# A change to a kernel

A Trainium2 kernel in raw Bass. Each change is traced through the code before it is run; then its result is given, and at the end why.

## The inputs

From the reference program:

~~~python
D_MODEL = 1024
BATCH = 1
SEQ = 1024
DEPTH = 1
DEC_BATCH = 8
DEC_SEQ = 8
PAST_LEN = 8192
PAGE_SIZE = 128
D_MIX = D_MODEL
D_S5 = D_MIX // 2
D_LRU = D_MIX - D_S5
S5_GROUP = 16
S5_GROUPS = D_S5 // S5_GROUP
S5_STATE = 64
LRU_HEADS = 8
LRU_HEAD_DIM = D_LRU // LRU_HEADS
CONV_W = 4
LRU_C = 8.0
N_MEM = 256
XA_HEADS = 4
XA_HEAD_DIM = D_MODEL // XA_HEADS
N_EXPERT_GROUPS = 4
EXPERTS_PER_GROUP = 8
N_EXPERTS = N_EXPERT_GROUPS * EXPERTS_PER_GROUP
TOP_K_IN_GROUP = 2
D_FF_EXPERT = D_MODEL // 4
EPS = 1e-6
kernel_name = "hymba_s5_rglru_hiermoe_step"
~~~

The reference program's inputs, by name, type and shape:

~~~text
x_prompt: float32 [1, 1024, 1024]
x_sample: float32 [8, 8, 1024]
mem_prompt: float32 [1, 256, 1024]
cache_mem_k: float32 [1, 8, 256, 4, 256]
cache_mem_v: float32 [1, 8, 256, 4, 256]
state_s5_re: float32 [1, 8, 32, 64]
state_s5_im: float32 [1, 8, 32, 64]
state_lru_h: float32 [1, 8, 512]
state_lru_conv: float32 [1, 8, 3, 512]
g_mix: float32 [1, 1024]
w_in: float32 [1, 1024, 1536]
s5_lam_re: float32 [1, 32, 64]
s5_lam_im: float32 [1, 32, 64]
s5_log_dt: float32 [1, 32]
s5_b_re: float32 [1, 32, 64, 16]
s5_b_im: float32 [1, 32, 64, 16]
s5_c_re: float32 [1, 32, 16, 64]
s5_c_im: float32 [1, 32, 16, 64]
s5_d: float32 [1, 32, 16]
s5_w_glu: float32 [1, 512, 512]
s5_b_glu: float32 [1, 512]
lru_conv_w: float32 [1, 4, 512]
lru_conv_b: float32 [1, 512]
lru_w_a: float32 [1, 8, 64, 64]
lru_b_a: float32 [1, 8, 64]
lru_w_x: float32 [1, 8, 64, 64]
lru_b_x: float32 [1, 8, 64]
lru_lam: float32 [1, 512]
w_out: float32 [1, 1024, 1024]
g_xa: float32 [1, 1024]
g_mem: float32 [1, 1024]
xa_w_q: float32 [1, 1024, 1024]
xa_w_k: float32 [1, 1024, 1024]
xa_w_v: float32 [1, 1024, 1024]
xa_w_o: float32 [1, 1024, 1024]
g_moe: float32 [1, 1024]
moe_w_group: float32 [1, 1024, 4]
moe_w_expert: float32 [1, 1024, 32]
moe_w_gate: float32 [1, 32, 1024, 256]
moe_w_up: float32 [1, 32, 1024, 256]
moe_w_down: float32 [1, 32, 256, 1024]
g_final: float32 [1024]
~~~

## The kernel

This version passes the check below. Parts that the changes do not touch are left out, as marked.

~~~python
import math
from contextlib import ExitStack
import concourse.bass as bass
from concourse import mybir
D = 1024
P = 128
KD = D // P
SEQ = 1024
NB, DS = 8, 8
TOK = SEQ + NB * DS
NT = (TOK + P - 1) // P
ROWS = [min(P, TOK - i * P) for i in range(NT)]
CHUNKS = [(0, 368), (368, 360), (728, 360)]
# ... lines 14 to 18 left out
CK = SEQ // L
CS = CK + NB
NM = 256
MT = NM // P
XH, XD = 4, 256
# ... lines 24 to 34 left out
        ("lru_conv_w", 16), ("lru_conv_b", 4), ("lru_b_a", 4), ("lru_b_x", 4), ("lru_lam", 4),
        ("state_lru_h", 32)]
COL, _at = {}, 0
for _n, _k in VECS:
    COL[_n] = _at
    _at += _k
NVEC = _at
# ... lines 42 to 48 stand in the diff
ht_full htm_ok d_full ya_ok yd_done y_st0 y_st1 x_go xw_in xg_in xt_full xt_free xgu_full xsilu_ok xprod_ok
xht_full xhtm_ok xd_full xya_ok xyd_ok xy_st f_in0 f_in1 f_in2 gf_in f_sum f_std f_out f_st0 f_st1 f_st2
fin_x"""
def hybrid_layer(nc, I, O, W):
    f32, i32, u32 = mybir.dt.float32, mybir.dt.int32, mybir.dt.uint32
    ALU, ACT, AX = mybir.AluOpType, mybir.ActivationFunctionType, mybir.AxisListType
    MUL, ADD, SUB = ALU.mult, ALU.add, ALU.subtract
    ctx = ExitStack()
    with ctx:
        def sb(name, shape, dt=f32):
            return ctx.enter_context(nc.sbuf_tensor(name, shape, dt))
        sem = {n: ctx.enter_context(nc.semaphore(n)) for n in SEMS.split()}
        bank = [ctx.enter_context(nc.psum_tensor(f"bank{b}", [P, 512], f32)) for b in range(8)]
        ident = sb("ident", [P, P])
        par = sb("par", [P, 232])
        convst = par[:, 136:232].rearrange("p (s k c) -> p s k c", s=NB, k=3)
        rstd = sb("rstd", [P, 12])
        ssq = sb("ssq", [P, 12])
        m4sp, m8sp, spt = sb("m4sp", [P, 4]), sb("m8sp", [P, 4]), sb("spt", [P, 24])
        zero1 = sb("zero1", [P, 2])
        warm = sb("warm", [P, 1])
        sp7 = sb("sp7", [P, 7, GP])
        pw = sb("pw", [P, 2, L + 1, GP])
        h0t = sb("h0t", [P, 2, NB, GP])
        fin = sb("fin", [P, 2, NB, GP])
        finp = sb("finp", [P, 2, GP])
        lh = sb("lh", [P, 1 + NB, CT])
        lc = sb("lc", [P, 1 + NB, 3, CT])
        rank_a = sb("arena", [P, 50960])
        def reg(at, *shape):
            n = 1
            for s in shape:
                n *= s
            ap = rank_a[:, at:at + n]
            if len(shape) == 1:
                return ap
            names = "abcdef"[:len(shape)]
            return ap.rearrange(f"p ({' '.join(names)}) -> p {' '.join(names)}", **dict(zip(names, shape)))
        R_KT, R_V, R_HT, R_UT, R_GL, R_XL = 0, 2048, 4096, 12800, 17152, 21504
# ... lines 88 to 97 left out
        KQ = 256
# ... lines 99 to 134 left out
        TP, TA, MA, MD = (0, 1), (6, 7), (2, 3), (4, 5)
# ... lines 136 to 141 left out
        ptmp2 = sb('ptmp2', [P, 96])
        rot = [rot1, rot2]
        def tile_fills(n):
            return 2 * (n + 1)
        HT_READY = [tile_fills((c0 + w - 1) // P) for c0, w in CHUNKS]
        G_TP0 = tile_fills(NT - 1) + 4
        TP_MEM = G_TP0 + 8
        TP_K = TP_MEM + 2 * MT
        def kv_fills(q):
            return 58 + 10 * (q // 2) + 2 * (q % 2) + MT
# ... lines 152 to 161 stand in the diff
        wout = reg(R_HT, KD, D)
        h2 = reg(50960 - KD * TOK, KD, TOK)
        wq = reg(R_E2, KD, D)
        wo = reg(R_UT, KD, D)
        qq = ht
        xns = [reg(R_E2 + 8192 + D * s, D) for s in range(2)]
# ... lines 168 to 174 stand in the diff
        probs = [reg(R_E2 + 2048 + NM * s, NM) for s in range(2)]
        pts = reg(R_E2 + 2560, MT, P)
        smx, srs = sb("smx", [P, 16]), sb("srs", [P, 16])
        wr = sb("wr", [P, KD, NG + NE])
        wcomb = sb("wcomb", [P, NT, 2])
        idxg, idxs = sb("idxg", [P, 48], u32), sb("idxs", [P, 48], u32)
        gcol = sb("gcol", [P, 2], u32)
        ctl = sb("ctl", [1, 24], i32)
        gmp = sb("gmp", [P, KD])
        ones, tri, iota = (reg(R_UT + KD * D + P * j, P) for j in range(3))
        val = reg(R_UT + KD * D + 3 * P, NT, 2)
        lg = reg(12288, NT, NG + NE)
        R_M = 50960 - KD * TOK
        xgt = [reg(R_M + 1024 * s, KD, P) for s in range(2)]
# ... lines 189 to 203 left out
        gu = [reg(a, 2, KD, FF) for a in (0, 4096, 8192, R_UT, R_UT + 4096)]
        dn = [reg(R_E2 + 2048 * s, 2, D) for s in range(4)]
        xg = [reg(R_E2 + 8192 + D * s, D) for s in range(3)]
# ... lines 207 to 213 left out
        def _(sp):
            def load_x(n):
                if n >= XR:
                    sp.wait_ge(sem["tp_full"], tile_fills(n - XR))
                sp.dma_start(xst[n % XR][0:ROWS[n], :], I["x"][n * P:n * P + ROWS[n], :]).then_inc(sem[f"x_in{n % XR}"], 16)
            def load_win(slot, c0):
                sp.dma_start(win[slot][:, :, :], I["w_in"][:, c0:c0 + 512].rearrange("(k p) n -> p k n", p=P)).then_inc(sem[f"win_in{slot}"], 16)
            for n in range(3):
                load_x(n)
            sp.dma_start(cstin[0:NB * 3 * CT, :], I["state_lru_conv"]).then_inc(sem["par_in"], 16)
# ... lines 224 to 234 left out
            sp.wait_ge(sem["ma_free"], MA_U)
            sp.dma_start(W["u"].rearrange("(k p) t -> p k t", p=P), ut[:, :, :]).then_inc(sem["u_out"], 16)
            sp.wait_ge(sem["ma_full"], MA_U)
# ... lines 238 to 250 left out
            sp.wait_ge(sem["tp_full"], TP_MEM + 2 * MT)
# ... lines 252 to 262 left out
            sp.wait_ge(sem["ylru_ok"], 3)
            sp.wait_ge(sem["tp_full"], TP_K + 4)
# ... lines 265 to 267 left out
            sp.wait_ge(sem["ma_full"], MA_KV)
            sp.dma_start(wout[:, :, :], I["w_out"].rearrange("(k p) n -> p k n", p=P)).then_inc(sem["wout_in"], 16)
            sp.wait_ge(sem["ma_full"], MA_KV + 12)
            sp.dma_start(xres[0:ROWS[8], 8, :], I["x"][SEQ:TOK, :]).then_inc(sem["x_res2"], 16)
            sp.wait_ge(sem["small_ok"], 2)
            ends = xl_t
            sp.dma_start(O["lru_h_p"], ends[0:4, 0:P]).then_inc(sem["small_out"], 16)
            sp.dma_start(O["lru_h_s"], ends[4:36, 0:P]).then_inc(sem["small_out"], 16)
            sp.dma_start(O["lru_c_p"], ends[0:12, P:2 * P]).then_inc(sem["small_out"], 16)
            sp.dma_start(O["lru_c_s"], ends[12:108, P:2 * P]).then_inc(sem["small_out"], 16)
            sp.wait_ge(sem["small_ok"], 3)
            for ri in range(2):
                sp.dma_start(O["s5_s"][ri], s5_t[:, ri, :]).then_inc(sem["small_out"], 16)
                sp.dma_start(O["s5_p"][ri], s5_t[0:GP, 2 + ri, :]).then_inc(sem["small_out"], 16)
            sp.wait_ge(sem["small_out"], 128)
            sp.wait_ge(sem["ys5_ok"], 3 * CT)
            sp.dma_start(wq[:, :, :], I["w_q"].rearrange("(k p) n -> p k n", p=P)).then_inc(sem["wq_in"], 16)
            sp.dma_start(wr[:, :, 0:NG], I["w_group"].rearrange("(p k) n -> p k n", p=P)).then_inc(sem["wr_in"], 16)
            sp.dma_start(wr[:, :, NG:], I["w_expert"].rearrange("(p k) n -> p k n", p=P)).then_inc(sem["wr_in"], 16)
            sp.dma_start(gmp[:, :], I["g_moe"].rearrange("a (b k) -> (a b) k", k=KD)).then_inc(sem["gmp_in"], 16)
            sp.wait_ge(sem["md_full"], 2 * NT)
            for b in range(NB):
                slot = CSLOT[b]
# ... lines 291 to 302 stand in the diff
                    return I[w][e].rearrange(f"({order}) n -> p k n", p=P)
                return I[w][bass.ds(e, 1)].rearrange(f"e ({order}) n -> p (e k) n", p=P)
            def load_gu(e, slot, s):
                for h, w in enumerate(("w_gate", "w_up")):
# ... lines 307 to 314 stand in the diff
                load_dn(e, e, sem[f"dn_in{e}"])
            for i in range(NT):
                sp.wait_ge(sem["xn2_ok"], NT + i + 1)
                sp.dma_start(W["xn"][i * P:i * P + ROWS[i], :], xns[i % 2][0:ROWS[i], :]).then_inc(sem[f"xn2_st{i % 2}"], 16)
            sp.wait_ge(sem["md_full"], 4 * NT)
            load_gu(3, 3, sem["gu_in3"])
# ... lines 321 to 342 left out
            for i in range(NT + 2):
                if i < NT:
                    r = ROWS[i]
# ... lines 346 to 349 left out
                if i >= 2:
# ... lines 351 to 353 left out
                    sp.dma_start(dst, fo[o % 3][0:ROWS[o], :]).then_inc(sem[f"f_st{o % 3}"], 16)
# ... lines 355 to 357 left out
        def _(pool):
            nc.gpsimd.memset(ident[:, :], 0.0).then_inc(sem["pool_own"], 1)
# ... lines 360 to 372 left out
            pool.wait_ge(sem["par_ok"], 1)
# ... lines 374 to 377 left out
            pool.wait_ge(sem["ma_full"], MA_S)
            nc.gpsimd.memset(tmat[:, :, :], 0.0).then_inc(sem["t_zero"], 1)
            pool.wait_ge(sem["end_ok"], 1)
            for m in range(MT):
                pool.dma_start(memr[m][:, :], I["mem"][m * P:m * P + P, :]).then_inc(sem[f"m_in{m}"], 16)
            def load_kv(q):
                src = I["wk"] if q < 4 else I["wv"]
                c0 = KQ * (q % 4)
                pool.dma_start(wkv[q % 3][:, :, :], src[:, c0:c0 + KQ].rearrange("(k p) n -> p k n", p=P)).then_inc(sem[f"wkv_in{q % 3}"], 16)
            def store_k(h):
                pool.wait_ge(sem["ma_free"], kv_fills(2 * h + 1))
                pool.dma_start(O["mem_k"][:, 512 * h:512 * h + 512].rearrange("(m p) d -> p m d", p=P), kst[h][:, :, :]).then_inc(sem["mk_out"], 16)
            pool.wait_ge(sem["ma_full"], MA_G)
            for q in range(3):
                load_kv(q)
            for q in range(3, 8):
                pool.wait_ge(sem["ma_full"], kv_fills(q - 3))
# ... lines 395 to 399 left out
            pool.wait_ge(sem["ma_free"], MA_KV)
            pool.dma_start(O["mem_v"].rearrange("(m p) d -> p m d", p=P), vv[:, :, :]).then_inc(sem["kv_out"], 16)
            pool.wait_ge(sem["md_full"], 2 * NT)
            nc.gpsimd.memset(ones[:, :], 1.0).then_inc(sem["pool_own"], 1)
            nc.gpsimd.memset(tri[:, :], 1.0).then_inc(sem["pool_own"], 1)
            nc.gpsimd.iota(iota[:, :], pattern=[[1, P]], base=0, channel_multiplier=0, allow_small_or_imprecise_dtypes=True).then_inc(sem["pool_own"], 1)
            nc.gpsimd.iota(val[:, :, :], pattern=[[P, NT], [TOK, 2]], base=1, channel_multiplier=1, allow_small_or_imprecise_dtypes=True).then_inc(sem["pool_own"], 1)
            pool.wait_ge(sem["pool_own"], 8)
            nc.gpsimd.affine_select(out=tri[:, :], in_=tri[:, :], compare_op=ALU.is_gt, fill=0.0, base=0, pattern=[[1, P]],
                                    channel_multiplier=-1).then_inc(sem["pool_own"], 1)
# ... lines 410 to 416 stand in the diff
            pool.wait_ge(sem["xn2_st1"], 64)
            for b in range(XGB):
                nc.gpsimd.memset(xg[b][:, :], 0.0).then_inc(sem["xg_clear"], 1)
            pool.wait_ge(sem["xg_clear"], XGB)
            pool.wait_ge(sem["idx_ok"], 1)
            def fetch(slot, b, done):
                nc.gpsimd.indirect_dma_start(out=xg[b][:, :], out_offset=None, in_=W["xn"],
                                             in_offset=bass.IndirectOffsetOnAxis(ap=idxg[:, slot:slot + 1], axis=0),
                                             bounds_check=TOK - 1, oob_is_err=False).then_inc(sem[done], 16)
            def store(slot, b, done):
                nc.gpsimd.indirect_dma_start(out=W["moe"], out_offset=bass.IndirectOffsetOnAxis(ap=idxs[:, slot:slot + 1], axis=0),
# ... lines 428 to 455 left out
        def _(pe):
            tp, ta, ma, md = Count(), Count(), Count(), Count()
            def claim(ring, count, free):
                n, size = count.next(), len(ring)
                if n >= size:
                    pe.wait_ge(sem[free], n - size + 1)
                return bank[ring[n % size]]
            pe.wait_ge(sem["ident_ok"], 1)
            def tile_t(src, r):
                for hf in range(2):
# ... lines 466 to 469 left out
                    last.then_inc(sem["tp_full"], 1)
# ... lines 471 to 473 left out
            def memory(q):
                pe.wait_ge(sem[f"wkv_in{q % 3}"], 16 * (q // 3 + 1))
                for m in range(MT):
# ... lines 477 to 479 left out
                    last.then_inc(sem["ma_full"], 1)
            def key_t(h):
                pe.wait_ge(sem["ma_free"], kv_fills(2 * h + 1))
                for m in range(MT):
# ... lines 484 to 486 left out
                    last.then_inc(sem["tp_full"], 1)
            def project(g, slot, fills, ci, between=None):
                pe.wait_ge(sem[f"win_in{slot}"], fills * 16)
                c0, w = CHUNKS[ci]
                if g == 0:
                    pe.wait_ge(sem["tp_free"], HT_READY[ci])
                for m in range(CT):
# ... lines 494 to 496 left out
                    last.then_inc(sem["ma_full"], 1)
                    if between is not None:
                        between(m)
            def gnat_t(h, q):
# ... lines 501 to 505 left out
                last.then_inc(sem["tp_full"], 1)
# ... lines 507 to 516 left out
            nc.tensor.transpose(b[:, 136:232], cstin[0:96, :], ident[0:96, 0:96]).then_inc(sem["par_full"], 1)
# ... lines 518 to 529 left out
            last.then_inc(sem["tp_full"], 1)
            pe.wait_ge(sem["bnat_in"], 16 * 18)
            for ri in range(2):
# ... lines 533 to 535 left out
                last.then_inc(sem["tp_full"], 1)
# ... lines 537 to 540 left out
            last.then_inc(sem["tp_full"], 1)
# ... lines 542 to 556 left out
            pe.wait_ge(sem["tp_free"], G_TP0 + 8)
            for gp in range(GP):
# ... lines 559 to 563 left out
                last.then_inc(sem["ma_full"], 1)
# ... lines 565 to 570 left out
            def gates(c):
                if c == 0:
                    pe.wait_ge(sem["gate_w_in"], 64)
                    pe.wait_ge(sem["xc_ok"], CT)
                for a in range(2):
                    for c0, w in CHUNKS:
                        b = claim(MA, ma, "ma_free")
                        nc.tensor.matmul(b[:, 0:w], wab[:, a, c, :], xc[:, c, c0:c0 + w], start=True, stop=True).then_inc(sem["ma_full"], 1)
            mem_t(0)
            pe.wait_ge(sem["hs_ok"], 1)
            pe.wait_ge(sem["t_in"], 16 * L)
            for gp in range(GP):
                if gp == GP // 2:
                    mem_t(1)
                bl = [claim(TAY, ta, "ta_free") for l in range(2)]
# ... lines 586 to 593 left out
            pe.wait_ge(sem["tp_free"], TP_MEM + 2 * MT)
# ... lines 595 to 601 left out
            for c in range(CT):
                pe.wait_ge(sem["yg_ok"], c + 1)
            for t0, t1 in TSPLIT:
                for m in range(CT):
                    b = claim(MA, ma, "ma_free")
                    for k in range(CT):
                        last = nc.tensor.matmul(b[:, 0:(t1 - t0) * CS], wglu[:, k, m * P:m * P + P], yd[:, k, t0 * CS:t1 * CS], start=k == 0, stop=k == CT - 1)
                    last.then_inc(sem["ma_full"], 1)
            pe.wait_ge(sem["lru_ends"], 1)
            b = claim(TP, tp, "tp_free")
            nc.tensor.transpose(b[0:36, 0:P], lh[:, :, :].rearrange("p s c -> p (s c)"), ident[:, :])
            nc.tensor.transpose(b[0:108, P:2 * P], lc[:, :, :, :].rearrange("p s k c -> p (s k c)"), ident[:, :]).then_inc(sem["tp_full"], 1)
            b = claim(TP, tp, "tp_free")
            for ri in range(2):
                nc.tensor.transpose(b[:, ri * P:ri * P + P], fin[:, ri, :, :].rearrange("p s g -> p (s g)"), ident[:, :])
            for ri in range(2):
                last = nc.tensor.transpose(b[0:GP, (2 + ri) * P:(3 + ri) * P], finp[:, ri, :], ident[:, :])
            last.then_inc(sem["tp_full"], 1)
            def resid(i, lhs, w):
                if i == 0:
                    pe.wait_ge(sem[w[1]], w[2])
                for nh in range(2):
                    b = claim(MD, md, "md_free")
                    for k in range(KD):
                        last = nc.tensor.matmul(b[0:ROWS[i], :], lhs(k, i), w[0][:, k, nh * 512:nh * 512 + 512], start=k == 0, stop=k == KD - 1)
                    last.then_inc(sem["md_full"], 1)
            def norm2_t(i, done):
                pe.wait_ge(sem["xn2_ok"], done + i + 1)
                r = ROWS[i]
                for hf in range(2):
                    b = claim(TP, tp, "tp_free")
                    for k in range(4):
                        c = (hf * 4 + k) * P
                        last = nc.tensor.transpose(b[:, k * P:k * P + r], xns[i % 2][0:r, c:c + P], ident[0:r, 0:r])
                    last.then_inc(sem["tp_full"], 1)
            def query(ci):
                c0, w = CHUNKS[ci]
                for m in range(KD):
                    b = claim(MA, ma, "ma_free")
                    for k in range(KD):
                        last = nc.tensor.matmul(b[:, 0:w], wq[:, k, m * P:m * P + P], h2[:, k, c0:c0 + w], start=k == 0, stop=k == KD - 1)
                    last.then_inc(sem["ma_full"], 1)
            pe.wait_ge(sem["ys5_ok"], 3 * CT)
            pe.wait_ge(sem["ylru_ok"], CT)
            for i in range(NT):
                resid(i, lambda k, i: (ut if k < CT else gl)[:, k % CT, i * P:i * P + ROWS[i]], (wout, "wout_in", 16))
# ... lines 648 to 650 left out
            pe.wait_ge(sem["tp_free"], TP_XA + 2 * 3)
            query(0)
            norm2_t(8, 0)
            pe.wait_ge(sem["tp_free"], TP_XA + 2 * 6)
            query(1)
            pe.wait_ge(sem["tp_free"], TP_XA + 18)
            query(2)
            def scores(s):
                c, h = s // XH, s % XH
                if s == 0:
                    pe.wait_ge(sem["ma_free"], MA_Q)
                for j in range(2):
                    b = claim(TA, ta, "ta_free")
                    for t in range(2):
                        c0 = c * 512 + (j * 2 + t) * P
                        for d in range(2):
                            last = nc.tensor.matmul(b[:, t * NM:t * NM + NM], qq[:, 2 * h + d, c0:c0 + P], kt[:, 2 * h + d, :], start=d == 0, stop=d == 1)
                    last.then_inc(sem["ta_full"], 1)
            def cache_t(s):
                slot = CSLOT[s]
                pe.wait_ge(sem[f"cache_in{slot}"], 32 * (CSLOT[:s].count(slot) + 1))
                for m in range(MT):
                    for hf in range(2):
                        b = claim(TP, tp, "tp_free")
                        for k in range(4):
                            c = (hf * 4 + k) * P
                            last = nc.tensor.transpose(b[:, k * P:k * P + P], cache[slot][:, 0, m, c:c + P], ident[:, :])
                        last.then_inc(sem["tp_full"], 1)
                return tp.n + 1
            def sample_scores(s, ktb_n):
                pe.wait_ge(sem["tp_free"], ktb_n)
                b = claim(TA, ta, "ta_free")
                q0 = SEQ + 32 * (s // 4)
                for h in range(XH):
                    for d in range(2):
                        last = nc.tensor.matmul(b[32 * h:32 * h + 32, 0:NM], qq[:, 2 * h + d, q0:q0 + 32], ktb[:, 2 * h + d, :], start=d == 0, stop=d == 1)
                last.then_inc(sem["ta_full"], 1)
            def sample_pt(s):
                pe.wait_ge(sem["spn_ok"], s + 1)
                b = claim(TP, tp, "tp_free")
                for m in range(MT):
                    last = nc.tensor.transpose(b[:, m * P:m * P + P], probs[s % 2][:, m * P:m * P + P], ident[:, :])
                last.then_inc(sem["tp_full"], 1)
# ... lines 694 to 705 stand in the diff
                    pe.wait_ge(sem["pn_ok"], 2 * s + j + 1)
                    b = claim(TP, tp, "tp_free")
                    for t in range(2):
                        for m in range(MT):
                            last = nc.tensor.transpose(b[:, (t * 2 + m) * P:(t * 2 + m + 1) * P], prob[s % 2][:, 2 * j + t, m * P:m * P + P], ident[:, :])
                    last.then_inc(sem["tp_full"], 1)
                ptr_n = tp.n + 1
# ... lines 713 to 718 stand in the diff
                h = s % XH
                for d in range(2):
                    b = claim(MA, ma, "ma_free")
                    for m in range(MT):
                        last = nc.tensor.matmul(b[:, :], vv[:, m, h * XD + d * P:h * XD + d * P + P], ptr[:, m, :], start=m == 0, stop=m == MT - 1)
                    last.then_inc(sem["ma_full"], 1)
                if s >= 1:
                    sample_pv(s - 1, pts_n)
                sample_scores(s, ktb_n)
            sample_pv(NB - 1, sample_pt(NB - 1))
            def router(i):
                if i == 0:
                    pe.wait_ge(sem["wr_in"], 32)
                pe.wait_ge(sem["tp_free"], TP_M + 2 * i + 2)
                b = claim(MA, ma, "ma_free")
# ... lines 734 to 742 stand in the diff
                    router(i - 2)
            norm2_t(8, NT)
            router(7)
            router(8)
            pe.wait_ge(sem["a_ok"], 1)
            b = claim(MD, md, "md_free")
            nc.tensor.matmul(b[:, 0:NE], tri[:, :], aa[:, 0, :], start=True, stop=True)
# ... lines 750 to 753 left out
            b = claim(MD, md, "md_free")
# ... lines 755 to 759 left out
            def rows_t(b, xb, ready, need, full, free):
                pe.wait_ge(sem[ready], need)
                for hf in range(2):
                    if free is not None:
                        pe.wait_ge(sem["t_free"], free + hf)
                    for k in range(4):
                        c = (hf * 4 + k) * P
                        last = nc.tensor.transpose(bank[hf][:, k * P:k * P + P], xg[xb][:, c:c + P], ident[:, :])
                    last.then_inc(sem[full], 1)
            def experts(j):
                return range(4 * j // 3, (4 * j + 3) // 3 + 1)
            def gate_up(j):
                for e in experts(j):
                    pe.wait_ge(sem[f"gu_in{e % GUB}"], (e // GUB + 1) * 32)
                for k in range(KD):
# ... lines 775 to 779 left out
            def prod_t(b, full):
                for k in range(2):
                    last = nc.tensor.transpose(bank[6 + b % 2][:, k * P:k * P + P], hpr[b % 2][:, k * P:k * P + P], ident[:, :])
                last.then_inc(sem[full], 1)
# ... lines 784 to 793 left out
            pe.wait_ge(sem["md_free"], 38)
# ... lines 795 to 829 left out
        def _(act):
            own = Count()
            ma, ta = Count(), Count()
# ... lines 833 to 844 left out
            def drain(ring, count, full, out, w, func, free, **kw):
                n = count.next()
                act.wait_ge(sem[full], n + 1)
                nc.scalar.activation(out, bank[ring[n % 2]][0:out.shape[0], 0:w] if isinstance(w, int) else w(bank[ring[n % 2]]), func, **kw).then_inc(sem[free], 1)
            def drain_u(ci, m):
                c0, w = CHUNKS[ci]
                drain(MA, ma, "ma_full", ut[:, m, :].rearrange("p (t k) -> p t k", t=L)[:, :, c0 // L:(c0 + w) // L],
                      lambda bk: bk[:, 0:w].rearrange("p (k t) -> p t k", t=L), ACT.Copy, "ma_free")
            def drain_x(ci, m):
                c0, w = CHUNKS[ci]
                if c0 + w <= SEQ:
                    drain(MA, ma, "ma_full", xl[:, m, 3 + c0:3 + c0 + w], w, ACT.Copy, "ma_free")
                else:
                    wp = SEQ - c0
                    act.wait_ge(sem["ma_full"], ma.n + 2)
                    link(nc.scalar.activation(xl[:, m, 3 + c0:3 + SEQ], bank[MA[(ma.n + 1) % 2]][:, 0:wp], ACT.Copy))
                    drain(MA, ma, "ma_full", xl[:, m, 3 + SEQ:].rearrange("p (s t) -> p s t", s=NB)[:, :, 3:],
# ... lines 862 to 866 left out
            act.wait_ge(sem["par_ok"], 2)
            nc.scalar.activation(spt[:, 4:8], spt[:, 0:4], ACT.Exp, scale=-1.0).then_inc(sem["spx_ok"], 1)
# ... lines 869 to 882 left out
            act.wait_ge(sem["tp_full"], tile_fills(NT - 1))
# ... lines 884 to 887 left out
            act.wait_ge(sem["tp_full"], G_TP0 + 8)
            act.wait_ge(sem["h_ok"], 1)
            for q in range(4):
                for l in range(2):
                    n = ta.next()
                    act.wait_ge(sem["ta_full"], n + 1)
                    nc.scalar.activation(klag[0:GC, q * 4:q * 4 + 4, l, :], bank[TAY[n % 4]][0:GC, :].rearrange("p (j n) -> p j n", j=4), ACT.Copy).then_inc(sem["ta_free"], 1)
# ... lines 895 to 897 left out
            for gp in range(GP):
                drain(MA, ma, "ma_full", st[:, :, gp, :], lambda bk: bk[:, 0:2 * CS].rearrange("p (r k) -> p r k", r=2), ACT.Copy, "ma_free")
# ... lines 900 to 906 left out
            for ci, (c0, w) in enumerate(CHUNKS):
                for m in range(CT):
                    drain(MA, ma, "ma_full", gl[:, m, c0:c0 + w], w, ACT.Gelu_apprx_tanh, "ma_free")
# ... lines 910 to 912 left out
            def lru_gates(c):
                tr, ti, ts_ = lru_w[c % 2]
                if c >= 2:
                    act.wait_ge(sem["ylru_ok"], c - 1)
                for a, dst in enumerate((tr, ti)):
                    for c0, w in CHUNKS:
                        bias = par[:, COL[("lru_b_a", "lru_b_x")[a]] + c:][:, 0:1]
                        drain(MA, ma, "ma_full", dst[:, c0:c0 + w], w, ACT.Sigmoid, "ma_free", bias=bias)
                act.wait_ge(sem["ma_free"], ma.n + 1)
                link(nc.scalar.activation(ts_[:, :], tr[:, :], ACT.Tanh, scale=m4sp[:, c:c + 1]))
                nc.scalar.activation(tr[:, :], tr[:, :], ACT.Exp, scale=m8sp[:, c:c + 1]).then_inc(sem["te_ok"], 1)
            def lru_root(c):
                ts_ = lru_w[c % 2][2]
                act.wait_ge(sem["sqrt_arg"], c + 1)
                nc.scalar.activation(ts_[:, :], ts_[:, :], ACT.Sqrt, scale=-1.0).then_inc(sem["sq_ok"], 1)
            def drain_kv(q):
                for m in range(MT):
                    dst = kst[q // 2][:, m, KQ * (q % 2):KQ * (q % 2) + KQ] if q < 4 else vv[:, m, KQ * (q - 4):KQ * (q - 4) + KQ]
                    drain(MA, ma, "ma_full", dst, KQ, ACT.Copy, "ma_free")
            for g in range(GRP):
                n = ta.next()
                act.wait_ge(sem["ta_full"], n + 1)
                nc.scalar.activation(uch[:, g, :], bank[TAY[n % 4]][:, 0:CS], ACT.Copy).then_inc(sem["ta_free"], 1)
            act.wait_ge(sem["spx_ok"], 2)
            for c in range(CT):
                lru_gates(c)
                drain_kv(2 * c)
                if c == 3:
                    for k in range(CT):
                        act.wait_ge(sem["ydc_ok"], k + 1)
                        nc.scalar.activation(yd[:, k, :], yd[:, k, :], ACT.Gelu_apprx_tanh).then_inc(sem["yg_ok"], 1)
                lru_root(c)
                drain_kv(2 * c + 1)
            for j, (t0, t1) in enumerate(TSPLIT):
                for m in range(CT):
# ... lines 948 to 950 left out
                    drain(MA, ma, "ma_full", sig[i % 2][:, 0:(t1 - t0) * CS], (t1 - t0) * CS, ACT.Sigmoid, "ma_free",
                          bias=par[:, COL["s5_b_glu"] + m:COL["s5_b_glu"] + m + 1])
            def square2(i, done, squares_):
                r = ROWS[i]
                act.wait_ge(sem["md_free"], 2 * done + 2 * i + 2)
# ... lines 956 to 959 left out
            for c0, w in CHUNKS:
                for m in range(KD):
                    drain(MA, ma, "ma_full", qq[:, m, c0:c0 + w], w, ACT.Copy, "ma_free")
            def exps(s):
                for j in range(2):
                    act.wait_ge(sem["mx_ok"], 2 * s + j + 1)
                    if s >= 2 and j == 0:
                        act.wait_ge(sem["tp_full"], TP_P + 2 + (7 * (s - 2) - 1 if s > 2 else 0))
                    n = ta.next()
                    for t in range(2):
                        q_ = (2 * s + j) % 4 * 2 + t
                        ins = nc.scalar.activation(prob[s % 2][:, 2 * j + t, :], bank[TA[n % 2]][:, t * NM:t * NM + NM], ACT.Exp,
                                                   scale=XD ** -0.5, bias=smx[:, q_:q_ + 1], accum_out=srs[:, q_:q_ + 1])
# ... lines 973 to 994 stand in the diff
                    square2(i, NT, squares3)
                if i >= 2:
                    drain(MA, ma, "ma_full", lg[0:ROWS[i - 2], i - 2, :], NG + NE, ACT.Copy, "ma_free")
            act.wait_ge(sem["lg_ok"], 1)
            nc.scalar.activation(g8[:, :, 4:8], g8[:, :, 0:4], ACT.Exp).then_inc(sem["gexp_ok"], 1)
            act.wait_ge(sem["edif_ok"], 1)
            nc.scalar.activation(cm(1)[:, 0:NT], cm(0)[:, 0:NT], ACT.Exp).then_inc(sem["eexp_ok"], 1)
            def silu(b, done):
                nc.scalar.activation(hsil[b % 2][:, :], bank[2 + b % 2][:, 0:FF], ACT.Silu).then_inc(sem[done], 1)
            def prod_copy(b, done):
                nc.scalar.activation(htr[b % 2][:, :, :].rearrange("p k t -> p (k t)"), bank[6 + b % 2][:, 0:FF], ACT.Copy).then_inc(sem[done], 1)
            def y_first(b, done):
                nc.scalar.activation(yst[b % 2][:, 0:512], bank[4][:, :], ACT.Copy).then_inc(sem[done], 1)
# ... lines 1008 to 1038 left out
        def _(dve):
            own = Count()
            tp, md = Count(), Count()
# ... lines 1042 to 1051 left out
            def full():
                n = tp.next()
                dve.wait_ge(sem["tp_full"], n + 1)
                return bank[TP[n % 2]]
            def params():
                dve.wait_ge(sem["par_full"], 1)
                b = bank[TAY[0]]
                V.tensor_copy(par[:, 0:NVEC], b[:, 0:NVEC]).then_inc(sem["par_cp"], 1)
                V.tensor_copy(par[:, 136:232], b[:, 136:232]).then_inc(sem["par_cp"], 1)
                dve.wait_ge(sem["par_cp"], 2)
                lam = par[:, COL["lru_lam"]:COL["lru_lam"] + 4]
                V.tensor_scalar(spt[:, 20:24], lam, -1.0, 0.0, MUL, ALU.max).then_inc(sem["par_ok"], 1)
                V.scalar_tensor_tensor(spt[:, 0:4], lam, -1.0, lam, MUL, ALU.max).then_inc(sem["par_ok"], 1)
# ... lines 1065 to 1069 left out
            def gain(cols, r, out_cols):
                for hf in range(2):
                    b = full()
                    V.tensor_tensor(out_cols(hf), b[:, :].rearrange("p (k t) -> p k t", k=4)[:, :, 0:r],
                                    cols[:, 4 * hf:4 * hf + 4].unsqueeze(2).to_broadcast([P, 4, r]), MUL).then_inc(sem["tp_free"], 1)
# ... lines 1075 to 1085 left out
            def softplus():
                dve.wait_ge(sem["spx_ok"], 1)
# ... lines 1088 to 1099 left out
                V.tensor_scalar(m8sp[:, :], acc, -8.0, None, MUL).then_inc(sem["spx_ok"], 1)
# ... lines 1101 to 1141 left out
            V.tensor_copy(sp7[:, :, :], b[:, 0:7 * GP].rearrange("p (j g) -> p j g", j=7)).then_inc(sem["tp_free"], 1)
            dve.wait_ge(sem["tp_free"], tp.n + 1)
            for ri in range(2):
# ... lines 1145 to 1147 left out
                V.tensor_copy(cnat[64:128, ri, :, :], bv[64:128, :, 1, :]).then_inc(sem["tp_free"], 1)
            b = full()
            V.tensor_copy(h0t[:, :, :, :], b[:, 0:256].rearrange("p (r s g) -> p r s g", r=2, s=NB)).then_inc(sem["tp_free"], 1)
            dve.wait_ge(sem["tp_free"], tp.n + 1)
# ... lines 1152 to 1172 left out
            def conv(cs):
                dve.wait_ge(sem["ma_free"], MA_X)
                xs = [xl[:, c, 3 + SEQ:].rearrange("p (s t) -> p s t", s=NB) for c in range(CT)]
                for c in cs:
# ... lines 1177 to 1187 left out
                    V.tensor_copy(spt[:, 0:1], spt[:, 0:1]).then_inc(sem["xc_ok"], 1)
                    dve.wait_ge(sem["xc_ok"], c + 1)
            def phases():
# ... lines 1191 to 1203 left out
                V.tensor_copy(spt[:, 0:1], spt[:, 0:1]).then_inc(sem["small_ok"], 1)
            for h in range(GP // GH):
# ... lines 1206 to 1209 left out
                if h == 1:
                    dve.wait_ge(sem["tp_full"], G_TP0 + 4)
# ... lines 1212 to 1217 left out
                for f in range(4):
                    b = full()
                    gp = h * GH + 2 * f
                    V.tensor_copy(gmat[:, gp:gp + 2, :, :].rearrange("p g r n -> p (g r n)"), b[:, :]).then_inc(sem["tp_free"], 1)
            softplus()
            phases()
            dve.wait_ge(sem["ma_free"], MA_S)
# ... lines 1225 to 1240 left out
            V.tensor_copy(finp[:, :, :], st[:, :, :, CK - 1]).then_inc(sem["end_ok"], 1)
            dve.wait_ge(sem["end_ok"], 1)
            link(V.tensor_copy(st[:, 0, :, CK - 1:CS - 1], h0t[:, 0, :, :].rearrange("p s g -> p g s")),
                 V.tensor_copy(st[:, 1, :, CK - 1:CS - 1], h0t[:, 1, :, :].rearrange("p s g -> p g s")))
            V.tensor_copy(spt[:, 0:1], spt[:, 0:1]).then_inc(sem["hs_ok"], 1)
# ... lines 1246 to 1255 left out
            def key_cols(h):
                for m in range(MT):
                    b = full()
                    V.tensor_copy(kt[:, 4 * h:4 * h + 4, m * P:m * P + P], b[:, :].rearrange("p (k t) -> p k t", k=4)).then_inc(sem["tp_free"], 1)
            for c in range(CT):
                if c in (1, 2):
                    key_cols(c - 1)
                if c == 3:
                    for k in range(CT):
# ... lines 1265 to 1268 left out
                        V.scalar_tensor_tensor(yd[:, k, :], ut[:, k, :], par[:, COL["s5_d"] + k:COL["s5_d"] + k + 1], yd[:, k, :], MUL, ADD).then_inc(sem["ydc_ok"], 1)
                xcc = xc[:, c, :]
                tr, ti, ts_ = lru_w[c % 2]
                dve.wait_ge(sem["te_ok"], c + 1)
# ... lines 1273 to 1275 left out
                V.scalar_tensor_tensor(ti[:, :], ts_[:, :], 1.0, tr[:, :], ADD, MUL).then_inc(sem["sqrt_arg"], 1)
                dve.wait_ge(sem["sq_ok"], c + 1)
# ... lines 1278 to 1286 left out
                if c == 0:
                    dve.wait_ge(sem["ma_free"], MA_G)
                V.tensor_tensor(gl[:, c, :], gl[:, c, :], xcc, MUL).then_inc(sem["ylru_ok"], 1)
            V.tensor_copy(spt[:, 0:1], spt[:, 0:1]).then_inc(sem["lru_ends"], 1)
            dve.wait_ge(sem["yg_ok"], CT)
            for j, (t0, t1) in enumerate(TSPLIT):
                for m in range(CT):
                    i = j * CT + m
                    dve.wait_ge(sem["ma_free"], MA_KV + i + 1)
# ... lines 1296 to 1301 left out
            V.tensor_copy(xl_t[0:108, P:2 * P], b[0:108, P:2 * P]).then_inc(sem["tp_free"], 1)
            dve.wait_ge(sem["tp_free"], tp.n + 1)
            V.tensor_copy(spt[:, 0:1], spt[:, 0:1]).then_inc(sem["small_ok"], 1)
            b = full()
            link(V.tensor_copy(s5_t[:, 0:2, :], b[:, 0:2 * P].rearrange("p (j n) -> p j n", j=2)))
            V.tensor_copy(s5_t[0:GP, 2:4, :], b[0:GP, 2 * P:].rearrange("p (j n) -> p j n", j=2)).then_inc(sem["tp_free"], 1)
            dve.wait_ge(sem["tp_free"], tp.n + 1)
            V.tensor_copy(spt[:, 0:1], spt[:, 0:1]).then_inc(sem["small_ok"], 1)
            def resid(i, done):
                r = ROWS[i]
                if done == 0:
                    dve.wait_ge(sem[f"x_res{i // 4}"], 16)
                for nh in range(2):
                    n = md.next()
                    dve.wait_ge(sem["md_full"], n + 1)
                    xs_ = xres[0:r, i, nh * 512:nh * 512 + 512]
                    V.tensor_tensor(xs_, xs_, bank[MD[n % 2]][0:r, :], ADD).then_inc(sem["md_free"], 1)
                dve.wait_ge(sem["sq2_ok"], done + i + 1)
                link(V.reciprocal(rstd[0:r, i:i + 1], rstd[0:r, i:i + 1]))
                if i >= 2:
                    dve.wait_ge(sem["tp_full"], (TP_M if done else TP_XA) + 2 * (i - 1))
                    if done:
                        dve.wait_ge(sem[f"xn2_st{i % 2}"], 16 * (i // 2))
                if done:
                    V.tensor_scalar(xns[i % 2][0:r, :].rearrange("p (k q) -> p q k", k=KD), xres[0:r, i, :].rearrange("p (q k) -> p q k", k=KD),
                                    rstd[0:r, i:i + 1], None, MUL).then_inc(sem["xn2_ok"], 1)
                else:
                    V.tensor_scalar(xns[i % 2][0:r, :], xres[0:r, i, :], rstd[0:r, i:i + 1], None, MUL).then_inc(sem["xn2_ok"], 1)
            def gain2(i, cols):
                gain(cols, ROWS[i], lambda hf: h2[:, 4 * hf:4 * hf + 4, i * P:i * P + ROWS[i]])
            for i in range(NT):
                resid(i, 0)
# ... lines 1334 to 1338 left out
            def maxima(s):
                fills = []
                for j in range(2):
# ... lines 1342 to 1345 left out
                    link(V.tensor_reduce(smx[:, q_:q_ + 2], bank[TA[n % 2]][:, :].rearrange("p (t m) -> p t m", t=2), AX.X, ALU.max))
                    V.tensor_scalar(smx[:, q_:q_ + 2], smx[:, q_:q_ + 2], -(XD ** -0.5), None, MUL).then_inc(sem["mx_ok"], 1)
                return fills
            def shares(s, fills):
                for j in range(2):
# ... lines 1351 to 1354 left out
                    V.tensor_tensor(pj, pj, srs[:, q_:q_ + 2].unsqueeze(2).to_broadcast([P, 2, NM]), MUL).then_inc(sem["pn_ok"], 1)
            def cache_k():
                for m in range(MT):
                    for hf in range(2):
                        b = full()
                        V.tensor_copy(ktb[:, 4 * hf:4 * hf + 4, m * P:m * P + P], b[:, :].rearrange("p (k t) -> p k t", k=4)).then_inc(sem["tp_free"], 1)
# ... lines 1361 to 1366 stand in the diff
                    b = full()
                    V.tensor_copy(ptr[:, :, j * 256:j * 256 + 256].rearrange("p m (t c) -> p t m c", t=2),
                                  b[:, :].rearrange("p (t m c) -> p t m c", t=2, m=2)).then_inc(sem["tp_free"], 1)
# ... lines 1370 to 1375 stand in the diff
                n = taf.next()
                dve.wait_ge(sem["ta_full"], n + 1)
                link(V.tensor_reduce(mx_, bank[TA[n % 2]][:, 0:NM], AX.X, ALU.max))
# ... lines 1379 to 1389 stand in the diff
            dve.wait_ge(sem["ma_free"], MA_R)
            dve.wait_ge(sem["ma_full"], MA_R)
            NEG = -3.0e38
            link(V.memset(g8[:, :, :], NEG))
            link(V.tensor_copy(g8[:, :, 0:4], lg[:, :, 0:NG]))
            link(*[V.max(m8[:, i, :], g8[:, i, :]) for i in range(NT)])
# ... lines 1396 to 1413 left out
            link(V.memset(oh[ROWS[8]:P, NT - 1, :, :], 0.0))
# ... lines 1415 to 1420 left out
            link(V.tensor_reduce(pgs, g8[:, :, 4:8], AX.X, ADD))
# ... lines 1422 to 1431 left out
            V.tensor_copy(cnt[:, 0, :], b[:, NT * NE:NT * NE + NE]).then_inc(sem["md_free"], 1)
            dve.wait_ge(sem["md_free"], n + 1)
# ... lines 1434 to 1462 left out
            V.tensor_scalar(v_, b[:, 0:48], 1.0, None, SUB).then_inc(sem["md_free"], 1)
            dve.wait_ge(sem["md_free"], 38)
# ... lines 1465 to 1481 left out
            def product(b, done):
                V.tensor_tensor(hpr[b % 2][:, :], hsil[b % 2][:, :], bank[2 + b % 2][:, FF:2 * FF], MUL).then_inc(sem[done], 1)
            def y_second(b, done):
                V.tensor_copy(yst[b % 2][:, 512:1024], bank[5][:, :]).then_inc(sem[done], 1)
# ... lines 1486 to 1543 left out
    I = {"x": dram_in("x", _np.concatenate([a["x_prompt"].reshape(SEQ, D), a["x_sample"].reshape(NB * DS, D)])),
         "mem": dram_in("mem", a["mem_prompt"].reshape(NM, D)),
         "wk": dram_in("wk", a["xa_w_k"][0]), "wv": dram_in("wv", a["xa_w_v"][0]), "w_in": dram_in("w_in", a["w_in"][0]),
         "w_glu": dram_in("w_glu", a["s5_w_glu"][0]),
         "lam_re": dram_in("lam_re", a["s5_lam_re"].reshape(GP, P)), "lam_im": dram_in("lam_im", a["s5_lam_im"].reshape(GP, P)),
         "log_dt": dram_in("log_dt", a["s5_log_dt"].reshape(GP, 2)),
# ... lines 1550 to 1559 left out
        I[name] = dram_in(name, a[name].reshape(rows, P))
    for key, name in (("w_a", "lru_w_a"), ("w_x", "lru_w_x")):
        v = dram_in(name, a[name].reshape(CT, 2, 64, 64))
        I[key] = [v[:, h, :, :].rearrange("c i j -> i c j") for h in range(2)]
# ... lines 1564 to 1576 left out
~~~

## The check

Each version is built for the chip and then run in the instruction-level simulator with its race detector on. The run must end, and the outputs must be finite and agree with the reference within bounds. A version can fail by a data race, a semaphore race, a deadlock, NaN or inf, wrong values, a read of memory that it has not written, or a refusal by the build. The simulator fills memory that was never written with NaN and refuses most reads of bytes that still belong to an earlier tile. The race detector takes semaphore waits and drains, with what follows from them, as order. Queue order serves between TensorE's matmuls and transposes, except in the row-tile case below; on another engine it does not order a compute instruction's write after an earlier compute instruction's read, whatever the distance. It also counts as data races, when nothing orders them, two engines on one PSUM bank and 32-partition quadrant, reads included; two matmuls from different row tiles of one tiling mode into one bank and quadrant; and two Pool instructions in which different Q7 cores both read or both write the same 16 partitions, the cores being counted from each operand's start partition. A wait on an engine's compute instruction covers its earlier compute instructions. Most reads of SBUF or PSUM bytes last written under another tensor's name are refused, padding included.

## Change 1, to the kernel above

~~~diff
--- before.py
+++ after.py
@@ -42,7 +42,7 @@
 SEMS = """x_in0 x_in1 x_in2 x_in3 m_in0 m_in1 par_in lam_in bnat_in state_in gate_w_in win_in0 win_in1 wkv_in0 wkv_in1
 wkv_in2 glu_in u_out u_in y_out0 y_out1 y_in0 y_in1 mk_out mm_ok mstd_ok klag_out t_in tp_full tp_free ta_full ta_free ma_full ma_free md_full md_free act_own
 dve_own pool_own ident_ok std_ok xn_ok dt_ok ang_ok trig_ok scal_ok gnat_ok h_ok klag_ok wab_zero t_zero
-small_ok par_ok par_full par_cp spx_ok xc_ok te_ok sqrt_arg sq_ok ylru_ok end_ok hs_ok ydc_ok yg_ok lru_ends kv_out small_out
+small_ok par_ok par_full par_cp spx_ok xc_ok te_ok sqrt_arg sq_ok ylru_ok end_ok hs_ok spv_full spo_ok msk_ok ydc_ok yg_ok lru_ends kv_out small_out
 ut_in ys5_ok wout_in wq_in wo_in x_res0 x_res1 x_res2 sq2_ok xn2_ok xn2_st0 xn2_st1 mx_ok pn_ok smx_ok
 spn_ok cache_in0 cache_in1 cache_in2 wr_in consts_ok lg_ok gexp_ok edif_ok eexp_ok a_ok r48_ok ro_ok ctl_ok
 idx_ok gu_in0 gu_in1 gu_in2 gu_in3 gu_in4 dn_in0 dn_in1 dn_in2 dn_in3 gmp_in xg_clear xg_in0 xg_in1 xg_in2 t_full t_free gu_full silu_ok prod_ok
@@ -152,10 +152,10 @@
         MA_U, MA_X1, MA_S, MA_X, MA_G, MA_KV = 12, 20, 36, 40, 52, 92
         MA_Q = MA_KV + 12 + 24
         MA_PV = MA_Q
-        MA_R = MA_PV + 16 + NB + NT
+        MA_R = MA_PV + 16 + NT
         TP_XA = TP_K + 4 + 2
         TP_P = TP_XA + 2 * NT
-        TP_M = TP_P + 16 + 5 * NB
+        TP_M = TP_P + 16 + 5 * NB + 2
         Y_TA0 = 8
         R_E2 = R_XL + NT * D
         xres = reg(R_XL, NT, D)
@@ -168,7 +168,9 @@
         squares2, squares3 = reg(R_E2 + 8192 + 2320, D), reg(R_E2 + 6144, D)
         cache = [reg(a, 2, MT, D) for a in (R_UT, R_UT + 4096, R_E2 + 4096)]
         CSLOT = [0, 1, 2, 0, 1, 2, 0, 2]
-        PV_DONE = [MA_PV + 3 * b + 5 for b in range(7)] + [MA_PV + 16 + NB]
+        SPV = (4, 5)
+        spo = reg(R_E2 + 11264, NM)
+        msk = sb("msk", [P, 4])
         prob = [reg(R_E2 + 8192 + 1024 * s, 4, NM) for s in range(2)]
         ptr = reg(R_E2 + 8192 + 2048, MT, 512)
         ktb = reg(R_E2, KD, NM)
@@ -291,12 +293,12 @@
                 if b == 2:
                     sp.wait_ge(sem["ma_full"], MA_Q)
                 if slot in CSLOT[:b]:
-                    sp.wait_ge(sem["ma_full"], PV_DONE[max(o for o in range(b) if CSLOT[o] == slot)])
+                    sp.wait_ge(sem["spv_full"], 1 + max(o for o in range(b) if CSLOT[o] == slot))
                 for j, w in enumerate(("ck", "cv")):
                     sp.dma_start(cache[slot][:, j, :, :], I[w][b * NM:b * NM + NM, :].rearrange("(m p) d -> p m d", p=P)).then_inc(sem[f"cache_in{slot}"], 16)
                 for after, k0 in ((6, 4), (7, 0)):
                     if b == after:
-                        sp.wait_ge(sem["ma_full"], PV_DONE[(4, 6)[after - 6]])
+                        sp.wait_ge(sem["spv_full"], (5, 7)[after - 6])
                         sp.dma_start(wo[:, k0:k0 + 4, :], I["w_o"][k0 * P:k0 * P + 512, :].rearrange("(k p) n -> p k n", p=P)).then_inc(sem["wo_in"], 16)
             def weights(w, e, order):
                 if isinstance(e, int):
@@ -307,8 +309,8 @@
                     sp.dma_start(gu[slot][:, h, :, :], weights(w, e, "p k")).then_inc(s, 16)
             def load_dn(e, slot, s):
                 sp.dma_start(dn[slot][:, :, :], weights("w_down", e, "k p")).then_inc(s, 16)
-            sp.wait_ge(sem["ma_full"], MA_PV + 16 + NB)
-            sp.wait_ge(sem["ma_free"], MA_PV + 16 + NB)
+            sp.wait_ge(sem["spv_full"], NB)
+            sp.wait_ge(sem["ma_free"], MA_PV + 16)
             sp.wait_ge(sem["kv_out"], 16)
             for e in range(3):
                 load_gu(e, e, sem[f"gu_in{e}"])
@@ -410,7 +412,7 @@
             pool.wait_ge(sem["pool_own"], 9)
             nc.gpsimd.memset(val[ROWS[8]:P, NT - 1, :], 0.0).then_inc(sem["pool_own"], 1)
             pool.wait_ge(sem["pool_own"], 10)
-            pool.wait_ge(sem["ma_full"], MA_PV + 16 + NB)
+            pool.wait_ge(sem["spv_full"], NB)
             nc.gpsimd.memset(lg[:, :, :], 0.0).then_inc(sem["consts_ok"], 1)
             pool.wait_ge(sem["ma_full"], MA_R)
             pool.wait_ge(sem["xn2_st0"], 80)
@@ -694,12 +696,20 @@
                 return tp.n + 1
             def sample_pv(s, pts_n):
                 pe.wait_ge(sem["tp_free"], pts_n)
-                b = claim(MA, ma, "ma_free")
-                for k in range(KD):
-                    c0 = 32 * (k // 2) + DS * (s % 4)
-                    for m in range(MT):
-                        last = nc.tensor.matmul(b[:, k * DS:k * DS + DS], cache[CSLOT[s]][:, 1, m, k * P:k * P + P], pts[:, m, c0:c0 + DS], start=m == 0, stop=m == MT - 1)
-                last.then_inc(sem["ma_full"], 1)
+                b = bank[SPV[s // 4]]
+                if s == 0:
+                    pe.wait_ge(sem["md_free"], 2 * NT)
+                for m in range(MT):
+                    for h in range(XH):
+                        last = nc.tensor.matmul(b[32 * h:32 * h + 32, 0:NM], pts[:, m, 32 * h:32 * h + 32], cache[CSLOT[s]][:, 1, m, h * XD:h * XD + XD],
+                                                start=s % 4 == 0 and m == 0, stop=s % 4 == 3 and m == MT - 1)
+                last.then_inc(sem["spv_full"], 1)
+            def group_t(g):
+                pe.wait_ge(sem["spo_ok"], g + 1)
+                b = claim(TP, tp, "tp_free")
+                for d in range(2):
+                    last = nc.tensor.transpose(b[:, d * P:d * P + P], spo[:, d * P:d * P + P], ident[:, :])
+                last.then_inc(sem["tp_full"], 1)
             scores(0)
             for s in range(8):
                 for j in range(2):
@@ -713,6 +723,8 @@
                 ktb_n = cache_t(s)
                 if s >= 1:
                     pts_n = sample_pt(s - 1)
+                if s == 5:
+                    group_t(0)
                 if s + 1 < 8:
                     scores(s + 1)
                 pe.wait_ge(sem["tp_free"], ptr_n)
@@ -734,9 +746,13 @@
                 for k in range(KD):
                     last = nc.tensor.matmul(b[0:ROWS[i], 0:NG + NE], h2[:, k, i * P:i * P + ROWS[i]], wr[:, k, :], start=k == 0, stop=k == KD - 1)
                 last.then_inc(sem["ma_full"], 1)
-            pe.wait_ge(sem["ma_free"], MA_PV + 16 + NB)
+            pe.wait_ge(sem["ma_free"], MA_PV + 16)
             for i in range(NT):
+                if i == 8:
+                    pe.wait_ge(sem["tp_free"], TP_M)
                 resid(i, lambda k, i: h2[:, k, i * P:i * P + ROWS[i]], (wo, "wo_in", 32))
+                if i == 0:
+                    group_t(1)
                 if i >= 1:
                     norm2_t(i - 1, NT)
                 if i >= 2:
@@ -973,22 +989,22 @@
                         if t == 0:
                             link(ins)
                     ins.then_inc(sem["ta_free"], 1)
-            def sample_out(s):
-                drain(MA, ma, "ma_full", h2[:, :, SEQ + DS * s:SEQ + DS * s + DS],
-                      lambda bk: bk[:, 0:KD * DS].rearrange("p (k t) -> p k t", k=KD), ACT.Copy, "ma_free")
+            def group_copy(g):
+                act.wait_ge(sem["spv_full"], 4 * g + 4)
+                nc.scalar.activation(spo[:, :], bank[SPV[g]][:, 0:NM], ACT.Copy).then_inc(sem["spo_ok"], 1)
             exps(0)
             for s in range(8):
                 if s + 1 < 8:
                     exps(s + 1)
                 for d in range(2):
                     drain(MA, ma, "ma_full", h2[:, 2 * (s % XH) + d, 512 * (s // XH):512 * (s // XH) + 512], 512, ACT.Copy, "ma_free")
-                if s >= 1:
-                    sample_out(s - 1)
+                if s == 4:
+                    group_copy(0)
                 act.wait_ge(sem["smx_ok"], s + 1)
                 n = ta.next()
                 nc.scalar.activation(probs[s % 2][:, :], bank[TA[n % 2]][:, 0:NM], ACT.Exp, scale=XD ** -0.5,
                                      bias=smx[:, 8 + s:9 + s], accum_out=srs[:, 8 + s:9 + s]).then_inc(sem["ta_free"], 1)
-            sample_out(NB - 1)
+            group_copy(1)
             act.wait_ge(sem["consts_ok"], 1)
             for i in range(NT + 2):
                 if i < NT:
@@ -1361,6 +1377,12 @@
             def sample_pts():
                 b = full()
                 V.tensor_copy(pts[:, :, :], b[:, 0:2 * P].rearrange("p (m c) -> p m c", m=2)).then_inc(sem["tp_free"], 1)
+            def group_out(g):
+                b = full()
+                c0 = SEQ + 32 * g
+                V.tensor_copy(h2[:, :, c0:c0 + 32].rearrange("p (h d) t -> p d h t", d=2), b[:, 0:2 * P].rearrange("p (d h t) -> p d h t", d=2, h=XH)).then_inc(sem["tp_free"], 1)
+            V.tensor_reduce(msk[:, :], ident[:, :].rearrange("p (h b t) -> p b h t", h=XH, b=4), AX.XY, ADD).then_inc(sem["msk_ok"], 1)
+            dve.wait_ge(sem["msk_ok"], 1)
             shares(0, maxima(0))
             for s in range(8):
                 for j in range(2):
@@ -1370,6 +1392,8 @@
                 cache_k()
                 if s >= 1:
                     sample_pts()
+                if s == 5:
+                    group_out(0)
                 if s + 1 < 8:
                     shares(s + 1, maxima(s + 1))
                 mx_, rs_ = smx[:, 8 + s:9 + s], srs[:, 8 + s:9 + s]
@@ -1379,11 +1403,13 @@
                 V.tensor_scalar(mx_, mx_, -(XD ** -0.5), None, MUL).then_inc(sem["smx_ok"], 1)
                 dve.wait_ge(sem["ta_free"], n + 1)
                 link(V.reciprocal(rs_, rs_))
-                V.tensor_scalar(probs[s % 2][:, :], probs[s % 2][:, :], rs_, None, MUL).then_inc(sem["spn_ok"], 1)
+                V.tensor_scalar(probs[s % 2][:, :], probs[s % 2][:, :], rs_, msk[:, s % 4:s % 4 + 1], MUL, MUL).then_inc(sem["spn_ok"], 1)
             sample_pts()
             dve.wait_ge(sem["gmp_in"], 16)
             for i in range(NT):
                 resid(i, NT)
+                if i == 0:
+                    group_out(1)
                 if i >= 1:
                     gain2(i - 1, gmp)
             gain2(NT - 1, gmp)
~~~

### Trace

1. Hunks in order.
- SEMS gains `spv_full`, `spo_ok`, `msk_ok`.
- `MA_R` loses NB, `TP_M` gains 2, and `PV_DONE` goes. New are `SPV = (4, 5)`, `spo` (256 words at R_E2+11264) and `msk` [P,4].
- SP: cache reloads, `wo` loads and the expert-weight gate now wait on `spv_full`.
- Pool: the `lg` memset waits on `spv_full` 8.
- PE: `sample_pv` writes 32-row blocks in bank 4 or 5 over four samples. `group_t` transposes `spo` through TP. It is called at s=5 and after the second `resid(0)`, and a `TP_M` wait is added at i=8.
- ACT: `group_copy` replaces `sample_out`.
- DVE: `group_out`, the mask reduction, and the mask as second scalar for `probs`.

2. Constants. TP fills in the attention loop are 16 for the prompt probabilities, 32 for cache keys and 8 for sample probabilities: 56 = 16+5*8. `group_t(0)` and `group_t(1)` add 2, giving `TP_M`. Both precede `norm2_t(0, NT)`, which is first issued at i=1. MA fills are 16 for prompt pv and then 9 for the router, which is `MA_R`. The counts agree.

3. Does the `exps` wait still mean what it did? For s=7 it needs TP_P+2+34 = TP_P+36. Iteration 0 makes 6 fills (2 ptr, 4 cache) and iterations 1 to 4 make 7 each, 34 in all; the two ptr fills of s=5 reach 36. `group_t(0)` comes after those, so `prob[1]` is free as required.

4. Space for `spo`. R_E2 = 21504+9216 = 30720, so `spo` is 41984 to 42240. `ptr` ends at 30720+11264 = 41984 and `h2` starts at 50960-8704 = 42256. `squares2` runs from R_E2+10512 to R_E2+11536 and overlaps `spo`, but ACT writes it in the first norm pass. The DVE results that depend on that pass feed everything before `spv_full` 4, so the overlap is ordered. The third `xg` buffer ends at R_E2+11264, exactly where `spo` begins.

5. Mask. `ident` viewed as (h b t) and summed over h and t gives `msk[p,b]` = 1 where p = 32h+8b+t. At s=5 column 1 keeps rows 32h+8 to 32h+15, the tokens of sample 5 in a query window starting at SEQ+32. Both pointer scalars are fp32. The other rows become zero and add nothing. The `msk_ok` wait orders the reduction before its reads, and `ident` is old data.

6. Do the start flags break accumulation? For s=0, m=0 each of h=0..3 starts a group at partitions 32h. The Trainium skill's page "PSUM — Partial Sum Buffer" says a first matmul clears the bits of its bank on the quadrants it writes. Each h owns one quadrant, so no group clears another. m=1 and s=1..3 accumulate, and s=4 starts again in bank 5. K is 128 throughout, so there is one row tile. Output width 256 fits a bank.

7. Layout out. Bank row 32h+8b+t holds token 8b+t of head h over 256 dims. The transpose of half d gives `b[:, d*128+32h+t']`. `group_out` writes that to `h2[:, 2h+d, SEQ+32g+t']`, where `sample_out` formerly put channel block k=2h+d. The values match.

8. Reuse of `pts`: DVE rewrites it only after `tp_full` of `sample_pt(s)`, which PE issues after `sample_pv(s-1)`. For s=7 the final `sample_pts` is paired with `sample_pt(NB-1)`. PE queue order plus that wait closes it.

9. SP gates. b=3 (slot 0, previous user 0) waits for `spv_full` 1, b=5 (slot 2, user 2) for 3, and b=7 (slot 2, user 5) for 6. `wo` k 4..7 lies over slot 1, last used by sample 4 (5), and k 0..3 over slot 0, last used by sample 6 (7). These are right. `spv_full` 8 also follows the last `qq` read in `sample_scores(7)`, so the `lg` memset and `gu` loads are covered.

10. Entry into banks 4 and 5. MD is (4, 5), and the first residual made fills n=0..17. `if s == 0: pe.wait_ge(sem["md_free"], 2 * NT)` waits for 18 drains, so `sample_pv(0)` finds both banks read.

11. Exit from bank 4. `group_copy(0)` reads bank 4 and increments `spo_ok`; PE passes `pe.wait_ge(sem["spo_ok"], g + 1)` with g=0 at s=5. A later MD fill of bank 4 follows it.

12. Exit from bank 5. ACT after the loop runs `group_copy(1)`: `act.wait_ge(sem["spv_full"], 4 * g + 4)` passes at 8, then it reads `bank[5][:, 0:256]` and raises `spo_ok` to 2. What does PE do after raising `spv_full` to 8? It passes `pe.wait_ge(sem["ma_free"], MA_PV + 16)`, then `resid(0)` with `wo_in` 32. The first MD claim is n=18, bank 4, needing `md_free` 17. The second is n=19, bank 5, needing `md_free` 18. Both values have stood since before `sample_pv(0)`, since `sample_pv` never counts in `md`.

13. Could another wait cover it? `ma_free` MA_PV+16 is raised by ACT's prompt drain for s=7, d=1, which ACT issues before the s=7 `probs` activation and `group_copy(1)`. `wo_in` 32 depends on `spv_full` 7, not on the copy. Even `sample_pt(7)` waiting on `spn_ok` 8 reaches only the s=7 exponential. The wait on `spo_ok` 2 sits inside `group_t(1)`, called `if i == 0` after `resid` has already issued both halves. The i=8 wait on `TP_M` is later still.

14. So PE's eight matmuls `b[0:128, :]` into bank 5, the first with start set, have no order after ACT's read of bank 5 on all four quadrants. The bank 4 half takes eight fp32 matmuls and may delay the clash, but timing is not an order. The PSUM page names a TensorE write beside a ScalarE read on one bank and quadrant as a collision.

15. Remaining places. `spo` is rewritten by `group_copy(1)` after `spv_full` 8, which follows PE's `group_t(0)` in its queue. `h2` tile 8 is read by `resid(8)` after `tp_free` reaches `TP_M`. DVE's order `resid(0)`, `group_out(1)`, `resid(1)`, `gain2(0)` matches PE's, so no cycle forms.

16. Weighing. Arithmetic, counts, space and gates hold. The one fault is the missing order between `group_copy(1)` reading bank 5 and MD fill 19 writing it, present on every schedule as an unordered pair. The forecast is a data race on PSUM, with wrong values only a possible consequence.

Verdict before the run: it fails with a data race (chance of passing: 4 in 100).

### Result

The version failed with a data race.

~~~text
PsumBankConflict: PSUM bank conflict (core 0): PE WRITE(bank5) and the earlier Activation READ(bank5) both use PSUM bank 5, partitions 0-31, and nothing orders them: the earlier instruction is Activation instruction #301 and engine PE is only synchronized with Activation instructions through #300.
Prior Instruction I-5989 : ACT Activation wait:S[spv_full]>=8 out=[dt.float32@arena_set+41984:[[50960, 128], [1, 256]]] in=[dt.float32@bank5_set:[[512, 128], [1, 256]], 0, 1, 0] func=ActivationFunctionType.Copy  update:S[spo_ok]++1
Current Instruction I-3237 :  PE Matmult wait:S[md_free]>=18 out=[dt.float32@bank5_set:[[512, 128], [1, 512]]] in=[dt.float32@arena_set+13312:[[50960, 128], [1, 512]], dt.float32@arena_set+42256:[[50960, 128], [1, 128]]] start_tensor_calc=True stop_tensor_calc=False tile_size=(128, 128) tile_position=(0, 0) 
~~~

## Trying a fix

Steps 12 to 14 found this fault: Activation's `spv_full` >= 8 copy of bank5 is `group_copy(1)`, instruction #301, and the PE matmult with `md_free` >= 18 is MD fill 19. One repair is to put `spo_ok` 2 before that fill.

~~~diff
--- before.py
+++ after.py
@@ -748,4 +748,5 @@
                 last.then_inc(sem["ma_full"], 1)
             pe.wait_ge(sem["ma_free"], MA_PV + 16)
+            pe.wait_ge(sem["spo_ok"], 2)
             for i in range(NT):
                 if i == 8:
~~~

The wait puts every matmul of the second residual after the ACT read of bank 5. ACT needs only `spv_full` 8 and the sample 7 softmax, which PE has issued by then, so no cycle should form. No count or space changes. The mask, the accumulation over four samples and the new `h2` views may still hide a second fault, since the run stopped first, but the trace's checks of them hold. Chance of passing: 88 in 100.

The patched version passed the check.

The run confirms that one wait on `spo_ok` 2 orders bank 5 and that no deadlock, wrong value or second fault shows; the patched version was not run on a chip. The fault is cured with more order than needed: the bank 4 half of `resid(0)` now waits too, giving up its possible overlap with `group_copy(1)`. A narrower place is inside `resid`, before the first matmul of `nh == 1` at `i == 0`, in the second pass only. Both passes call `resid`, and in the first one the same wait would deadlock, since `spo_ok` is raised only later, in the attention that needs the first pass.

## Why change 1 failed

The rule is in the check and on the Trainium skill's PSUM page: a TensorE write beside a ScalarE read on one bank and quadrant raises `PSUM_COLLISION` and can spoil the read. A chip is harmed if the two overlap; the eight matmuls on bank 4 come first and may hide it (not run).

Before the change `sample_pv` claimed MA banks, and the drain in `sample_out` raised the `ma_free` that `claim` waits for.

The trace in hindsight. The forecast before the run was right. Steps 12 and 13 decided it: fill 19 needs only the old `md_free` 18, and the only wait on `spo_ok` 2 comes after both halves.

Recounted: 56 TP fills plus 2, 16 plus 9 MA fills, `TP_P` plus 36, `spo` at 41984 to 42240, and cache gates 1, 3 and 6.

Step 4 rests in part on left-out lines for when `squares2` is written. The patched version, which adds only this wait, settles for the simulator the doubts over the `spo` overlap, the accumulation flags, the mask and the layout. Step 14 holds all four quadrants unordered; the message prints only partitions 0-31.

To carry over. When a change borrows PSUM banks from a ring without counting in its claims, look for a wait that, directly or through other waits, puts the borrower's last read before the ring's next fill of each borrowed bank where the two share a quadrant, separately for every bank.
